# A change to a kernel

A Trainium2 kernel in raw Bass. Each change is traced through the code before it is run; then its result is given, and at the end why.

## The inputs

From the reference program:

~~~python
D_MODEL = 1024
BATCH = 1
SEQ = 1024
DEPTH = 1
DEC_BATCH = 1
DEC_SEQ = 4096
PAST_LEN = 128
GRID_W = 64
D_MIX = D_MODEL
NA_HEAD_DIM = 64
NA_HEADS = (D_MIX // 2) // NA_HEAD_DIM
NA_WIDTH = NA_HEADS * NA_HEAD_DIM
NA_WIN_H = 8
NA_WIN_W = 16
NA_QBLK = 16
NA_KBLK = 32
RET_HEAD_DIM = 128
RET_HEADS = (D_MIX // 2) // RET_HEAD_DIM
RET_WIDTH = RET_HEADS * RET_HEAD_DIM
RET_CHUNK = 128
ROPE_BASE = 10000.0
NORM_EPS = 1e-6
IN_WIDTH = 4 * NA_WIDTH + 4 * RET_WIDTH
kernel_name = 'hybrid_na_retention_encoder'
_drawn_inputs = setup_inputs
def setup_inputs(seed: int = 0) -> dict:
    key = jax.random.key(seed)
    ks = jax.random.split(key, 16)
    f32 = jnp.float32
    base = jnp.log(-jnp.log1p(-(2.0 ** (-5.0 - jnp.arange(RET_HEADS, dtype=f32)))))
    return {
        'x_prompt': jax.random.normal(ks[0], (BATCH, SEQ, D_MODEL), f32),
        'x_sample': jax.random.normal(ks[1], (DEC_BATCH, DEC_SEQ, D_MODEL), f32),
        'c_prompt': jax.random.normal(ks[2], (BATCH, D_MODEL), f32),
        'c_sample': jax.random.normal(ks[3], (DEC_BATCH, D_MODEL), f32),
        'norm_gain': 1.0 + 0.02 * jax.random.normal(ks[4], (DEPTH, D_MODEL), f32),
        'w_ada': 0.5 * D_MODEL ** -0.5 * jax.random.normal(ks[5], (DEPTH, D_MODEL, 3 * D_MODEL), f32),
        'b_ada': 0.02 * jax.random.normal(ks[6], (DEPTH, 3 * D_MODEL), f32),
        'w_in': D_MODEL ** -0.5 * jax.random.normal(ks[7], (DEPTH, D_MODEL, IN_WIDTH), f32),
        'na_q_gain': 1.0 + 0.02 * jax.random.normal(ks[8], (DEPTH, NA_HEAD_DIM), f32),
        'na_k_gain': 1.0 + 0.02 * jax.random.normal(ks[9], (DEPTH, NA_HEAD_DIM), f32),
        'na_rpb': 0.02 * jax.random.normal(ks[10], (DEPTH, NA_HEADS, 2 * NA_WIN_H - 1, 2 * NA_WIN_W - 1), f32),
        'ret_decay_f': base[None] + 0.01 * jax.random.normal(ks[11], (DEPTH, RET_HEADS), f32),
        'ret_decay_b': base[None] + 0.01 * jax.random.normal(ks[12], (DEPTH, RET_HEADS), f32),
        'ret_out_gain': 1.0 + 0.02 * jax.random.normal(ks[13], (DEPTH, RET_HEADS, RET_HEAD_DIM), f32),
        'w_out': D_MIX ** -0.5 * jax.random.normal(ks[14], (DEPTH, D_MIX, D_MODEL), f32),
    }
def setup_inputs(seed=0):
    import zlib
    import numpy as np
    out = dict(_drawn_inputs(seed))
    spreads = {}
    factors = {'norm_gain': 8.0,
     'b_ada': 3.763,
     'na_q_gain': 8.0,
     'na_k_gain': 8.0,
     'na_rpb': 8.0,
     'ret_out_gain': 8.0}
    for name, (base, spread) in spreads.items():
        noise = np.random.default_rng([zlib.crc32(name.encode()), seed]).standard_normal(out[name].shape)
        drawn = base * np.exp(spread * noise) if base else spread * noise
        out[name] = __import__('jax').numpy.asarray(drawn.astype(out[name].dtype))
    for name, factor in factors.items():
        out[name] = (out[name] * factor).astype(out[name].dtype)
    return out
~~~

## The kernel

This version passes the check below. Parts that the changes do not touch are left out, as marked.

~~~python
from contextlib import ExitStack
import concourse.bass as bass
import numpy as np
from concourse import mybir
F32 = mybir.dt.float32
F32R = mybir.dt.float32r
BF16 = mybir.dt.bfloat16
ALU = mybir.AluOpType
ACT = mybir.ActivationFunctionType
AX = mybir.AxisListType
P = 128
D = 1024
KB = D // P
T_SAMPLE, T_PROMPT = 4096, 1024
T = T_SAMPLE + T_PROMPT
TILES = T // P
PAIRS = TILES // 2
HALF = D // 2
NH, NHD = 8, 64
# ... lines 20 to 23 left out
QR, QC = 8, 16
KR, KC = 15, 32
KEYS = KR * KC
WIN_H, WIN_W = 8, 16
NDR, NDC = 2 * WIN_H - 1, 2 * WIN_W - 1
MASKED = 1.0e30
# ... lines 30 to 33 left out
STRIPS = (
# ... lines 35 to 38 left out
GH = 4
GW = GH * NHD
def at_least(eng, sem, count):
    if isinstance(count, int) and count <= 0:
        return
    eng.wait_ge(sem, count)
def apart(passed):
    def wait_apart(eng, sem, count):
        at_least(eng, sem, count)
        if not isinstance(count, int):
            eng.sem_inc(passed, 1)
# ... lines 50 to 55 left out
def modulation_stage(nc, cT, w_ada, b_ada, norm_gain, rpb, ident, modx, exps, gate_rows,
                     bias_rows):
    with ExitStack() as ctx:
        sb = lambda n, s, d=F32: ctx.enter_context(nc.sbuf_tensor(n, s, d))
        sem = lambda n: ctx.enter_context(nc.semaphore(n))
# ... lines 61 to 73 left out
        small_in, ada_in = sem("small_in"), [sem(f"ada_in{k}") for k in range(KB)]
# ... lines 75 to 79 left out
        def _(sp):
            sp.dma_start(cond[:], cT).then_inc(small_in, 16)
            sp.dma_start(b_rows[0:1, :], b_ada).then_inc(small_in, 16)
            sp.dma_start(b_rows[1:2, :], b_ada).then_inc(small_in, 16)
            sp.dma_start(gain[:], norm_gain).then_inc(small_in, 16)
            sp.dma_start(rpb_rows[:], rpb).then_inc(small_in, 16)
            for k in range(KB):
                sp.dma_start(ada[:, k, :], w_ada[k * P:(k + 1) * P, :]).then_inc(ada_in[k], 16)
            wait_apart(sp, spread_made, 6)
            for k in range(3):
                sp.dma_start(bias_rows[:, k].rearrange("c hd x -> hd c x"), spread[:, k]).then_inc(mod_stored, 16)
            wait_apart(sp, mod_made, 6)
            sp.dma_start(gate_rows, mod[:, 2 * D:3 * D]).then_inc(mod_stored, 16)
            wait_apart(sp, mod_stored, 64)
        @block.gpsimd
        def _(pool):
            nc.gpsimd.memset(ident[:], 0.0).then_inc(ident_made, 1)
# ... lines 97 to 99 left out
            nc.gpsimd.memset(exps[:], -0.5).then_inc(ident_made, 1)
        @block.scalar
        def _(act):
# ... lines 103 to 105 left out
        def _(dve):
            nc.vector.memset(spread[:], MASKED).then_inc(spread_made, 1)
# ... lines 108 to 125 left out
            for n in range(6):
                nc.vector.tensor_tensor(mod[:, 512 * n:512 * (n + 1)], banks[n][0:2, :],
                                        b_rows[:, 512 * n:512 * (n + 1)], ALU.add).then_inc(mod_made, 1)
# ... lines 129 to 138 left out
            nc.vector.tensor_copy(modx[:, t_s:TILES, :],
                                  one_seq[:, 1:2, :].to_broadcast([P, TILES - t_s, 16])).then_inc(modx_made, 1)
        @block.tensor
        def _(pe):
            pe.wait_ge(silu_made, 1)
            for k in range(KB):
                pe.wait_ge(ada_in[k], 16)
                for n in range(6):
                    last = nc.tensor.matmul(banks[n][0:2, :], silu_c[:, k, :], ada[:, k, 512 * n:512 * (n + 1)],
                                            start=(k == 0), stop=(k == KB - 1))
            last.then_inc(mod_summed, 1)
            pe.wait_ge(ident_made, 2)
            pe.wait_ge(mod_made, 6)
# ... lines 152 to 157 stand in the diff
        sem = lambda n: ctx.enter_context(nc.semaphore(f"{tag}_{n}"))
        self.nc, self.x_tiles, self.w, self.modx, self.ident = nc, x_tiles, w, modx, ident
        self.half, self.reverse = half_eps, reverse
        self.w_hi, self.w_lo = sb("w_hi", [P, KB, 4 * HALF], F32R), sb("w_lo", [P, KB, 4 * HALF], F32R)
        self.x = sb("x", [P, 2, D])
        self.h_full = sb("h_full", [P, D])
        self.h_hi, self.h_lo = sb("h_hi", [P, 2, KB, P], F32R), sb("h_lo", [P, 2, KB, P], F32R)
        self.junk = sb("junk", [P, D], BF16)
        self.work = sb("work", [P, 4096])
        self.x_stat = sb("x_stat", [P, 4])
        self.mod_now = sb("mod_now", [P, 2, 16])
        self.turn_banks = [ctx.enter_context(nc.psum_tensor(f"{tag}_turn{j}", [P, 4, P], F32)) for j in range(2)]
        self.wait_apart = apart(sem("passed"))
        self.x_in = [sem("x_in0"), sem("x_in1")]
        self.w_in = [sem("w_in0"), sem("w_in1")]
        self.w_hi_made, self.w_lo_made = sem("w_hi_made"), sem("w_lo_made")
        self.x_squared, self.x_mean, self.x_rstd = sem("x_squared"), sem("x_mean"), sem("x_rstd")
        self.x_normed, self.x_turned, self.mod_placed = sem("x_normed"), sem("x_turned"), sem("mod_placed")
        self.h_modulated, self.h_hi_made, self.h_split = sem("h_modulated"), sem("h_hi_made"), sem("h_split")
        self.projected = sem("projected")
    def tile(self, s):
        return TILES - 1 - s if self.reverse else s
    def load_x(self, sp, s, par):
        self.wait_apart(sp, self.x_normed, s - 1)
        sp.dma_start(self.x[:, par, :], self.x_tiles[self.tile(s)]).then_inc(self.x_in[par], 16)
    def load_w(self, sp):
        for k in range(KB):
            if k >= 2:
                self.wait_apart(sp, self.w_lo_made, k - 1)
            sp.dma_start(self.work[:, 2048 * (k % 2):2048 * (k % 2 + 1)],
                         self.w[k * P:(k + 1) * P, :]).then_inc(self.w_in[k % 2], 16)
    def split_w_hi(self, act, k):
        act.wait_ge(self.w_in[k % 2], 16 * (k // 2 + 1))
        self.nc.scalar.activation(self.w_hi[:, k, :], self.work[:, 2048 * (k % 2):2048 * (k % 2 + 1)],
                                  ACT.Copy).then_inc(self.w_hi_made, 1)
    def split_w_lo(self, dve, k):
        dve.wait_ge(self.w_hi_made, k + 1)
        self.nc.vector.tensor_tensor(self.w_lo[:, k, :], self.work[:, 2048 * (k % 2):2048 * (k % 2 + 1)],
                                     self.w_hi[:, k, :].bitcast(F32), ALU.subtract).then_inc(self.w_lo_made, 1)
# ... lines 197 to 201 left out
    def mean_x(self, dve, s):
        dve.wait_ge(self.x_squared, s + 1)
        self.nc.vector.tensor_scalar(self.x_stat[:, 1:2], self.x_stat[:, 0:1], 1.0 / D, EPS, ALU.mult,
                                     ALU.add).then_inc(self.x_mean, 1)
# ... lines 206 to 234 left out
    def split_h(self, dve, s, par):
        dve.wait_ge(self.h_modulated, s + 1)
        at_least(dve, self.projected, 4 * (s - 1))
        hi = self.h_hi[:, par].rearrange("p k t -> p (k t)")
        lo = self.h_lo[:, par].rearrange("p k t -> p (k t)")
        self.nc.vector.tensor_copy(hi, self.h_full[:]).then_inc(self.h_hi_made, 1)
        dve.wait_ge(self.h_hi_made, s + 1)
        self.nc.vector.tensor_tensor(lo, self.h_full[:], hi.bitcast(F32), ALU.subtract).then_inc(self.h_split, 1)
    def project(self, pe, s, par, n, bank):
# ... lines 244 to 246 left out
        for k in range(KB):
            if isinstance(s, int) and s == 0 and n == 0:
                pe.wait_ge(self.w_lo_made, k + 1)
# ... lines 250 to 253 left out
def attention_in_stage(nc, x_tiles, w, gains, modx, ident, exps, qT_d, kT_d, vg_d):
    with ExitStack() as ctx:
        f = Front(nc, ctx, "a", x_tiles, w, modx, ident, exps, False)
        sb = lambda n, s, d=F32: ctx.enter_context(nc.sbuf_tensor(n, s, d))
        sem = lambda n: ctx.enter_context(nc.semaphore(n))
        gain = sb("qk_gain", [P, 2])
# ... lines 260 to 275 left out
        def _(sp):
# ... lines 277 to 280 left out
            def store_vg(t, par):
                wait_apart(sp, vg_made, 2 * t + 2)
                sp.dma_start(vg_d[t], vg[:, par, :]).then_inc(vg_stored[par], 16)
            def store_qk(i):
                tokens = bass.ds(i * 2 * P, 2 * P)
                wait_apart(sp, k_split, 4 * i + 4)
                for odd in range(2):
# ... lines 288 to 290 left out
                    for part in range(2):
                        sp.dma_start(kT_d.rearrange("d (j x) t -> d j x t", x=2)
                                     [part * NHD:(part + 1) * NHD, :, odd, tokens],
                                     k_parts[rows, part].bitcast(F32)).then_inc(qk_stored, 16)
            def body(i, last):
                for par in range(2):
                    t = 2 * i + par
                    if not last:
                        f.load_x(sp, t + 2, par)
                    store_vg(t, par)
                store_qk(i)
# ... lines 302 to 306 left out
        def _(pool):
# ... lines 308 to 310 left out
            def body(i, last):
                for par in range(2):
                    t = 2 * i + par
                    for a in range(2):
                        wait_apart(pool, meaned, 2 * t + a + 1)
                        nc.gpsimd.tensor_tensor(stat[:, 2, a, :], stat[:, 1, a, :], exps[:, 0:NH],
                                                ALU.pow).then_inc(rstd_made, 1)
                    if not (last and par == 1):
                        f.place_mod(pool, t + 1, 1 - par)
                    if not last:
                        f.rstd_x(pool, t + 2)
            over_pairs(pool, body)
        @block.scalar
        def _(act):
# ... lines 325 to 329 left out
            def body(i, last):
                for par in range(2):
                    t = 2 * i + par
                    for a in range(2):
                        act.wait_ge(f.projected, 4 * t + a + 1)
                        at_least(act, summed, 2 * t + a - 1)
                        nc.scalar.activation(squares[:, a, :], banks[a][:], ACT.Square).then_inc(squared, 1)
                    if not (last and par == 1):
                        f.modulate(act, t + 1, 1 - par)
                    act.wait_ge(f.projected, 4 * t + 3)
                    at_least(act, vg_stored[par], 16 * i)
                    nc.scalar.activation(vg[:, par, 0:HALF], banks[2][:], ACT.Copy).then_inc(vg_made, 1)
                    if not last:
                        f.square_x(act, t + 2, par, i + 1)
                    act.wait_ge(f.projected, 4 * t + 4)
                    nc.scalar.activation(vg[:, par, HALF:D], banks[3][:], ACT.Silu).then_inc(vg_made, 1)
            over_pairs(act, body)
        @block.vector
        def _(dve):
# ... lines 349 to 385 left out
            def body(i, last):
                for par in range(2):
                    t = 2 * i + par
                    norm_heads(t, 0)
                    norm_heads(t, 1)
                    if not (last and par == 1):
                        f.split_h(dve, t + 1, 1 - par)
                    if not last:
                        f.mean_x(dve, t + 2)
                        f.norm_x(dve, t + 2, par)
                    heads_out(i, t, par, 0)
                    heads_out(i, t, par, 1)
                    split_k(t, par)
            over_pairs(dve, body)
        @block.tensor
        def _(pe):
# ... lines 402 to 408 left out
            def body(i, last):
                for par in range(2):
                    t = 2 * i + par
                    for n in range(4):
                        if n < 2:
                            at_least(pe, qk_normed, 2 * t + n - 1)
                        else:
                            at_least(pe, vg_made, 2 * t + n - 3)
                        f.project(pe, t, par, n, banks[n][:])
                        if n == 1 and not (last and par == 1):
                            f.turn_x(pe, t + 1)
                        if n == 2:
                            turn_heads(t, 0)
                    turn_heads(t, 1)
            over_pairs(pe, body)
def retention_in_stage(nc, x_tiles, w, decays, rope, modx, ident, exps, part_d, qf_d, kv_d, gate_d):
    with ExitStack() as ctx:
        f = Front(nc, ctx, "r", x_tiles, w, modx, ident, exps, True)
        sb = lambda n, s, d=F32: ctx.enter_context(nc.sbuf_tensor(n, s, d))
        sem = lambda n: ctx.enter_context(nc.semaphore(n))
        raw = f.work[:, 0:1024].rearrange("p (a n) -> p a n", a=2)
# ... lines 430 to 440 left out
        part = sb("part", [P, HALF])
# ... lines 442 to 452 left out
        decay_in, lg_made, pos_made = sem("decay_in"), sem("lg_made"), sem("pos_made")
# ... lines 454 to 466 left out
        def _(sp):
# ... lines 468 to 480 left out
            def body(i, last):
                for par in range(2):
                    s = 2 * i + par
                    if not last:
                        f.load_x(sp, s + 2, par)
                    if not (isinstance(i, int) and s == 0):
                        store_late(s - 1)
                    wait_apart(sp, q_decayed, 2 * s + 1)
                    sp.dma_start(qf_d[f.tile(s)], q_dec[:, 0]).then_inc(qf_stored, 16)
                    wait_apart(sp, gate_made, s + 1)
                    sp.dma_start(gate_d[f.tile(s)], gate).then_inc(gate_stored, 16)
                    if not last:
                        load_cs(s + 2, par)
# ... lines 494 to 498 left out
        def _(pool):
# ... lines 500 to 512 left out
            def body(i, last):
                for par in range(2):
                    s = 2 * i + par
                    if not (last and par == 1):
                        f.place_mod(pool, s + 1, 1 - par)
                    if not last:
                        f.rstd_x(pool, s + 2)
            over_pairs(pool, body)
        @block.scalar
        def _(act):
# ... lines 523 to 541 left out
            def body(i, last):
                for par in range(2):
# ... lines 544 to 554 left out
                    nc.scalar.activation(v, proj[0][:], ACT.Copy).then_inc(v_made, 1)
                    act.wait_ge(qk_turned, 2 * s + 1)
                    at_least(act, q_decayed, 2 * s)
                    nc.scalar.activation(turned[:, 0], qk_banks[0][:].rearrange("p h n -> p (h n)"),
                                         ACT.Copy).then_inc(turned_out, 1)
# ... lines 560 to 565 left out
                    nc.scalar.activation(turned[:, 1], qk_banks[1][:].rearrange("p h n -> p (h n)"),
                                         ACT.Copy).then_inc(turned_out, 1)
# ... lines 568 to 570 left out
        def _(dve):
            dve.wait_ge(lg_made, 1)
# ... lines 573 to 582 left out
            nc.vector.tensor_tensor(within[:].rearrange("p h n -> p (h n)"), weighted[:], part[:],
                                    ALU.subtract).then_inc(expo_made, 1)
# ... lines 585 to 600 left out
            def late(s, par):
# ... lines 602 to 607 left out
                if isinstance(s, int) and s == T_PROMPT // P - 1:
                    nc.vector.memset(state[:, par, 0:HALF // 2], 0.0).then_inc(state_decayed, 1)
                    dve.wait_ge(state_decayed, s + 1)
                    dve.wait_ge(kv_b_done, s + 1)
                    nc.vector.memset(state[:, par, HALF // 2:], 0.0).then_inc(state_made, 1)
# ... lines 613 to 620 left out
                nc.vector.tensor_tensor(state[:, par], state[:, par], kv_bank[:], ALU.add).then_inc(state_made, 1)
# ... lines 622 to 671 left out
        def _(pe):
# ... lines 673 to 731 left out
            over_pairs(pe, body)
            s = TILES - 1
            scores(s)
# ... lines 735 to 741 stand in the diff
        tables = sb("bias_tables", [P, 2, 3, GH, KEYS])
        k_strip = sb("k_strip", [P, 2, GH, KR * W], F32R)
        q_strip = sb("q_strip", [P, 2, GH, QR * W])
        q_block = sb("q_block", [P, 2, 2, GH, P], F32R)
        v_strip = sb("v_strip", [P, 2, W // 8, GW])
        out = sb("na_out", [P, 2, COLS, GW])
        biased = sb("biased", [P, 4, KEYS])
# ... lines 749 to 755 stand in the diff
        t_banks = [ctx.enter_context(nc.psum_tensor(f"t_bank{j}", [P, 4, P], F32)) for j in range(2)]
        o_banks = [ctx.enter_context(nc.psum_tensor(f"o_bank{j}", [P, 512], F32)) for j in range(2)]
        wait_apart = apart(sem("n_passed"))
        cleared, masked_placed = [sem("cleared0"), sem("cleared1")], sem("masked_placed")
# ... lines 760 to 766 left out
        G_BODIES = len(STRIPS) // 2
        BODIES = NH // GH * G_BODIES
        UNITS = 2 * COLS
        STEPS = UNITS * GH
# ... lines 771 to 774 left out
        def _(sp):
# ... lines 776 to 782 left out
            def load_pass(b, half):
                g, q0, k0 = rows_of(b, half)
                heads = slice(g * GH, (g + 1) * GH)
                wait_apart(sp, scored, STEPS * b + HALF_STEPS * (half - 1))
                sp.dma_start(k_strip[:, half].bitcast(F32), kT_d[:, heads, bass.ds(k0 * W, KR * W)]).then_inc(strip_in[half], 16)
                for rows in (slice(0, NHD), slice(NHD, P)):
                    sp.dma_start(q_strip[rows, half],
                                 qT_d[:, heads, bass.ds(q0 * W, QR * W)]).then_inc(strip_in[half], 16)
                wait_apart(sp, valued, STEPS * b + HALF_STEPS * (half - 1))
# ... lines 792 to 795 left out
            def store_pass(b, half):
                g, q0, _ = rows_of(b, half)
# ... lines 798 to 801 left out
            def fill(n):
                g, edge = FILLS[n]
                for r in range(QR):
# ... lines 805 to 810 left out
                    for k in range(3):
                        rows = bias_rows[:, k].rearrange("c (h r) x -> c h (r x)", h=NH)
                        sp.dma_start(tables[r * QC:(r + 1) * QC, n % 2, k, :, key0 * KC:(key0 + WIN_H) * KC],
                                     rows[:, g * GH:(g + 1) * GH, dr0 * KC:(dr0 + WIN_H) * KC]
# ... lines 815 to 823 stand in the diff
                    load_pass(b, half)
                    store_pass(b - 1, half)
            vg_rows = vg_d.rearrange("t (r w) n -> (t r) w n", w=W)
            na_rows = na_d.rearrange("t (r w) n -> (t r) w n", w=W)
            load_pass(0, 0)
# ... lines 829 to 835 stand in the diff
                if g > 0:
                    body(b0)
# ... lines 838 to 843 stand in the diff
                if g == 0:
                    refill(3, b0 + G_BODIES - 2)
            for half in range(2):
                store_pass(BODIES - 1, half)
            for half in range(2):
# ... lines 849 to 855 stand in the diff
                    wait_apart(pool, strip_in[half], 48 * (b + 1))
                wait_apart(pool, scored, STEPS * b + GH * (u - 1))
                src = q_strip[:, half].rearrange("p h (r w) -> p h r w", r=QR)[:, :, :, QC * n:QC * (n + 1)]
                hi, lo = (q_block[:, u % 2, j].rearrange("p h (r w) -> p h r w", r=QR) for j in range(2))
                nc.gpsimd.tensor_copy(hi, src).then_inc(q_placed, 1)
                wait_apart(pool, q_placed, 2 * (UNITS * b + u) + 1)
                nc.gpsimd.tensor_tensor(lo, src, hi.bitcast(F32), ALU.subtract).then_inc(q_placed, 1)
            def body(b):
                for u in range(UNITS):
                    place_q(b, u)
            place_q(0, 0)
            place_q(0, 1)
            nc.gpsimd.memset(tables[:, 1], MASKED).then_inc(cleared[1], 1)
# ... lines 869 to 873 left out
        def _(act):
            def exponentiate(b, j):
                act.wait_ge(biased_made, STEPS * b + j + 1)
# ... lines 877 to 879 left out
                nc.scalar.activation(probs[:, j % 4].rearrange("p (c r w) -> p c r w", r=KR, w=8),
                                     biased[:, j % 4].rearrange("p (r c w) -> p c r w", r=KR, w=8), ACT.Exp, scale=-1.0,
                                     bias=neg_max[:, j % 4:j % 4 + 1],
                                     accum_out=sums[:, j // GH % 4, j % GH:j % GH + 1]).then_inc(exped, 1)
            def take_out(b, j):
                act.wait_ge(probs_turned, STEPS * b + j + 1)
                at_least(act, valued, STEPS * b + j - 1)
# ... lines 887 to 900 stand in the diff
            def add_bias(b, slot, j):
                at_least(dve, exped, STEPS * b + j - 3)
                wait_apart(dve, scored, STEPS * b + j + 1)
                nc.vector.tensor_tensor_reduce(out=biased[:, j % 4, :], in0=s_banks[j % 4][:, 0:KEYS],
                                               in1=tables[:, slot, KIND[j // GH % COLS], j % GH, :], scale=1.0,
                                               scalar=3.0e38, op0=ALU.add, op1=ALU.min,
                                               accum_out=neg_max[:, j % 4:j % 4 + 1]).then_inc(biased_made, 1)
            def take_out(b, j):
                dve.wait_ge(probs_turned, STEPS * b + j + 1)
                at_least(dve, valued, STEPS * b + j - 1)
                nc.vector.tensor_copy(probs_T[0:GROUP_KEYS, 1], t_banks[1][0:GROUP_KEYS]).then_inc(turned_dve, 1)
            def scale_unit(b, u):
                n = UNITS * b + u + 1
                dve.wait_ge(valued, GH * n)
                nc.vector.reciprocal(inverse[:, u % 2, :], sums[:, u % 4, :]).then_inc(inverted, 1)
                dve.wait_ge(inverted, n)
                if u % COLS == 0:
                    at_least(dve, out_stored[u // COLS], 16 * QR * b)
                nc.vector.tensor_tensor(out[:, u // COLS % 2, u % COLS].rearrange("p (h d) -> p h d", h=GH),
# ... lines 920 to 932 stand in the diff
                dve.wait_ge(tables_in[n0], 48 * QR)
                body(b0, n0 % 2, g == 0)
                dve.wait_ge(tables_in[n0 + 1], 48 * QR)
# ... lines 936 to 942 stand in the diff
        @block.tensor
        def _(pe):
            def score(b, j):
                u, h = j // GH, j % GH
# ... lines 947 to 957 left out
            def turn(b, j):
                pe.wait_ge(exped, STEPS * b + j + 1)
# ... lines 960 to 964 left out
            def value(b, j):
                u, h = j // GH, j % GH
                pe.wait_ge(turned_act if j % 2 == 0 else turned_dve, STEPS // 2 * b + j // 2 + 1)
# ... lines 968 to 980 left out
            def body(b, last):
                for k in range(STEPS):
                    if k + 3 < STEPS:
                        score(b, k + 3)
                    elif not last:
                        score(b + 1, k + 3 - STEPS)
                    if k + 1 < STEPS:
                        turn(b, k + 1)
                    elif not last:
                        turn(b + 1, 0)
                    value(b, k)
            body(0, False)
            with pe.Fori(1, BODIES - 1) as b:
                body(b, False)
            body(BODIES - 1, True)
def out_stage(nc, x_tiles, w_out, ret_gain, gate_rows, decays, na_d, vg_d, part_d, qf_d, kv_d, gate_d, ident, exps, y_tiles):
# ... lines 997 to 1004 stand in the diff
        out_gate = sb("out_gate", [P, 2, D])
        x = sb("x", [P, 2, D])
        part, qf, kv, gate, na_gate = (sb(n, [P, 2, HALF]) for n in ("part", "qf", "kv", "gate", "na_gate"))
        mix = sb("mix", [P, 2, D])
        state = sb("state_f", [P, 2, HALF])
        total = sb("total", [P, HALF])
        squares = sb("squares", [P, HALF])
        stat = sb("stat", [P, 3, RH])
        m_hi, m_lo = sb("m_hi", [P, 2, KB, P], F32R), sb("m_lo", [P, 2, KB, P], F32R)
        y = sb("y", [P, 2, D])
        cross_bank = ctx.enter_context(nc.psum_tensor("o_cross", [P, 512], F32))
# ... lines 1016 to 1023 stand in the diff
        gained, normed, mixed, mix_turned = sem("gained"), sem("normed"), sem("mixed"), sem("mix_turned")
        hi_made, lo_made, projected, scaled, added = sem("hi_made"), sem("lo_made"), sem("projected"), sem("scaled"), sem("added")
        y_stored = [sem("y_stored0"), sem("y_stored1")]
        block = ctx.enter_context(nc.Block())
        @block.sync
        def _(sp):
            def load_tile(t, par):
                wait_apart(sp, mixed, t - 1)
# ... lines 1032 to 1034 left out
                sp.dma_start(mix[:, par, 0:HALF], na_d[t]).then_inc(tile_in[par], 16)
                sp.dma_start(na_gate[:, par], vg_d[t][:, HALF:D]).then_inc(tile_in[par], 16)
            def load_x(t, par):
                wait_apart(sp, added, t - 1)
                sp.dma_start(x[:, par], x_tiles[t]).then_inc(x_in[par], 16)
            def store_y(t, par):
                wait_apart(sp, added, t + 1)
                sp.dma_start(y_tiles[t], y[:, par]).then_inc(y_stored[par], 16)
            sp.dma_start(lg[:], decays.partition_broadcast(P)).then_inc(const_in, 16)
            sp.dma_start(gain[:], ret_gain.partition_broadcast(P)).then_inc(const_in, 16)
            for s in range(2):
# ... lines 1046 to 1055 stand in the diff
                for par in range(2):
                    t = 2 * i + par
                    if not last:
                        load_tile(t + 2, par)
                    store_y(t, par)
                    if not last:
                        load_x(t + 2, par)
# ... lines 1063 to 1072 stand in the diff
                wait_apart(pool, tile_in[par], 96 * (i + 1))
                nc.gpsimd.tensor_tensor(gate[:, par], gate[:, par], gain[:], ALU.mult)
                nc.gpsimd.tensor_tensor(mix[:, par, 0:HALF], mix[:, par, 0:HALF], na_gate[:, par],
                                        ALU.mult).then_inc(gained, 1)
# ... lines 1077 to 1087 stand in the diff
            act.wait_ge(const_in, 64)
            nc.scalar.activation(lg[:], lg[:], ACT.Exp).then_inc(lg_made, 1)
            act.wait_ge(lg_made, 2)
            nc.scalar.activation(chunk_decay[:], lg[:, 0:RH], ACT.Exp, scale=float(C)).then_inc(decay_made, 1)
            def square(t):
                act.wait_ge(totalled, t + 1)
                at_least(act, summed, t)
                nc.scalar.activation(squares[:], total[:], ACT.Square).then_inc(squared, 1)
            def high(t, par):
                act.wait_ge(mix_turned, t + 1)
                at_least(act, projected, 2 * (t - 1))
                for j in range(2):
                    last = nc.scalar.activation(m_hi[:, par, 4 * j:4 * j + 4].rearrange("p k t -> p (k t)"),
# ... lines 1101 to 1116 stand in the diff
            dve.wait_ge(lg_made, 1)
            nc.vector.tensor_scalar(lg[:], lg[:], -1.0, None, ALU.mult).then_inc(lg_made, 1)
            nc.vector.memset(state[:, 1], 0.0).then_inc(state_made, 1)
            def carry(t, par, i):
                dve.wait_ge(tile_in[par], 96 * (i + 1))
                dve.wait_ge(state_made, t + 1)
                at_least(dve, crossed, t)
                if isinstance(t, int) and t == T_SAMPLE // P - 1:
                    nc.vector.memset(state[:, par], 0.0).then_inc(state_made, 1)
                    return
                for h in range(RH):
                    cols = slice(h * RHD, (h + 1) * RHD)
                    last = nc.vector.scalar_tensor_tensor(out=state[:, par, cols], in0=state[:, 1 - par, cols],
# ... lines 1130 to 1144 stand in the diff
                for h in range(RH):
                    cols = slice(h * RHD, (h + 1) * RHD)
                    last = nc.vector.scalar_tensor_tensor(out=mix[:, par, HALF + h * RHD:HALF + (h + 1) * RHD],
                                                          in0=total[:, cols], scalar=stat[:, 2, h:h + 1],
                                                          in1=gate[:, par, cols], op0=ALU.mult, op1=ALU.mult)
                last.then_inc(mixed, 1)
            def low(t, par):
                dve.wait_ge(hi_made, t + 1)
                for j in range(2):
                    hi = m_hi[:, par, 4 * j:4 * j + 4].bitcast(F32)
                    last = nc.vector.tensor_tensor(m_lo[:, par, 4 * j:4 * j + 4], turn_banks[j][:], hi, ALU.subtract)
                last.then_inc(lo_made, 1)
# ... lines 1157 to 1163 left out
            def add_x(t, par, i):
                dve.wait_ge(x_in[par], 16 * (i + 1))
                dve.wait_ge(scaled, 2 * t + 2)
                nc.vector.tensor_tensor(y[:, par], y[:, par], x[:, par], ALU.add).then_inc(added, 1)
# ... lines 1168 to 1190 stand in the diff
            body(0, False, 0)
            with dve.Fori(1, seam - 2) as i:
                body(i, False, 0)
            body(seam - 2, False, 0)
            body(seam - 1, False, 0)
            with dve.Fori(seam, PAIRS - 1) as i:
# ... lines 1197 to 1199 left out
        def _(pe):
            def cross(t, par, i):
                pe.wait_ge(state_made, t + 1)
                pe.wait_ge(tile_in[par], 96 * (i + 1))
                at_least(pe, totalled, t)
                for h in range(RH):
                    cols = slice(h * C, (h + 1) * C)
                    last = nc.tensor.matmul(cross_bank[:, cols], qf[:, par, cols], state[:, 1 - par, cols],
                                            start=True, stop=True)
                last.then_inc(crossed, 1)
            def turn(t, par):
                pe.wait_ge(mixed, t + 1)
                at_least(pe, lo_made, t)
                for k in range(KB):
                    last = nc.tensor.transpose(turn_banks[k // 4][:, k % 4, :], mix[:, par, k * P:(k + 1) * P],
                                               ident[:])
                last.then_inc(mix_turned, 1)
            def project(t, par, n):
# ... lines 1218 to 1248 stand in the diff
        qT_d = dram("qT_d", (NHD, NH, T))
# ... lines 1250 to 1264 stand in the diff
    inv = np.float32(10000.0) ** (-np.arange(half, dtype=np.float32) / np.float32(half))
    pos = np.concatenate([np.arange(T_SAMPLE), np.arange(T_PROMPT)]).astype(np.float32)
    angle = pos[:, None] * inv[None, :]
    return np.stack([np.cos(angle), np.sin(angle)], axis=1).astype(np.float32).reshape(TILES, P, 2, half)
def kernel(x_prompt, x_sample, c_prompt, c_sample, norm_gain, w_ada, b_ada, w_in, na_q_gain, na_k_gain, na_rpb,
           ret_decay_f, ret_decay_b, ret_out_gain, w_out):
# ... lines 1271 to 1273 left out
    arrays = {
# ... lines 1275 to 1280 left out
        "qk_gain": np.stack([np.tile(np.asarray(g)[0], 2) for g in (na_q_gain, na_k_gain)], axis=1),
# ... lines 1282 to 1295 left out
~~~

## The check

Each version is built for the chip and then run in the instruction-level simulator with its race detector on. The run must end, and the outputs must be finite and agree with the reference within bounds. A version can fail by a data race, a semaphore race, a deadlock, NaN or inf, wrong values, a read of memory that it has not written, or a refusal by the build. The simulator fills memory that was never written with NaN and refuses most reads of bytes that still belong to an earlier tile.

## Change 1, to the kernel above

~~~diff
--- before.py
+++ after.py
@@ -152,6 +152,24 @@
             for j in range(16):
                 last = nc.tensor.transpose(cols_bank[:, j, :], mod[:, j * P:(j + 1) * P], ident[0:2, 0:2])
             last.then_inc(cols_turned, 1)
+class Weights:
+    def __init__(self, nc, ctx, tag, w, width):
+        self.nc, self.w = nc, w
+        with nc.sbuf_tensor(f"{tag}_raw", [P, KB, width], F32) as self.raw:
+            pass
+        self.lo, self.hi = (ctx.enter_context(nc.sbuf_tensor(f"{tag}_{n}", [P, KB, width], F32R)) for n in ("lo", "hi"))
+        self.landed = [ctx.enter_context(nc.semaphore(f"{tag}_landed{j}")) for j in range(2)]
+        self.hi_made, self.lo_made = (ctx.enter_context(nc.semaphore(f"{tag}_{n}")) for n in ("hi_made", "lo_made"))
+    def load(self, sp, k):
+        at_least(sp, self.landed[k % 2], 16 * (k // 2))
+        sp.dma_start(self.raw[:, k], self.w[k * P:(k + 1) * P, :]).then_inc(self.landed[k % 2], 16)
+    def make_hi(self, act, k):
+        act.wait_ge(self.landed[k % 2], 16 * (k // 2 + 1))
+        self.nc.scalar.activation(self.hi[:, k], self.raw[:, k], ACT.Copy).then_inc(self.hi_made, 1)
+    def make_lo(self, dve, k):
+        dve.wait_ge(self.hi_made, k + 1)
+        self.nc.vector.tensor_tensor(self.lo[:, k], self.raw[:, k], self.hi[:, k].bitcast(F32),
+                                     ALU.subtract).then_inc(self.lo_made, 1)
 class Front:
     def __init__(self, nc, ctx, tag, x_tiles, w, modx, ident, half_eps, reverse):
         sb = lambda n, s, d=F32: ctx.enter_context(nc.sbuf_tensor(f"{tag}_{n}", s, d))
@@ -735,7 +753,7 @@
             key_values(s, 1, kv_b_done)
             key_values(s, 0, kv_f_done)
             outputs(s, 1)
-def attention_stage(nc, qT_d, kT_d, vg_d, bias_rows, ident, na_d):
+def attention_stage(nc, qT_d, kT_d, vg_d, bias_rows, ident, masked_d, w_out, na_d):
     with ExitStack() as ctx:
         sb = lambda n, s, d=F32: ctx.enter_context(nc.sbuf_tensor(n, s, d))
         sem = lambda n: ctx.enter_context(nc.semaphore(n))
@@ -749,7 +767,6 @@
         probs = sb("probs", [P, 4, KEYS])
         probs_T = sb("probs_T", [P, 2, 4, P])
         neg_max = sb("neg_max", [P, 4])
-        masked = sb("masked", [P, KEYS])
         sums = sb("sums", [P, 4, GH])
         inverse = sb("inverse", [P, 2, GH])
         s_banks = [ctx.enter_context(nc.psum_tensor(f"s_bank{j}", [P, 512], F32)) for j in range(4)]
@@ -815,9 +832,8 @@
                                      ).then_inc(tables_in[n], 16)
             def refill(n, b):
                 wait_apart(sp, biased_made, STEPS * (b + 1))
-                sp.dma_start(tables[:, n % 2].rearrange("p k h n -> p (k h) n"),
-                             masked[:].unsqueeze(1).to_broadcast([P, 3 * GH, KEYS])).then_inc(masked_placed, 16)
-                wait_apart(sp, masked_placed, 16 * (n - 1))
+                sp.dma_start(tables[:, n % 2], masked_d).then_inc(masked_placed, 16)
+                wait_apart(sp, masked_placed, 16 * n)
                 fill(n)
             def body(b):
                 for half in range(2):
@@ -829,7 +845,9 @@
             wait_apart(sp, cleared[0], 1)
             fill(0)
             load_pass(0, 1)
-            wait_apart(sp, cleared[1], 2)
+            wait_apart(sp, cleared[1], 1)
+            sp.dma_start(masked_d, tables[:, 1]).then_inc(masked_placed, 16)
+            wait_apart(sp, masked_placed, 16)
             fill(1)
             for g in range(NH // GH):
                 b0, b_group = g * G_BODIES, g
@@ -838,6 +856,9 @@
                     refill(3 * g + 1, b0 - 1)
                 body(b0 + 1)
                 refill(3 * g + 2, b0)
+                if g > 0:
+                    for k in range(KB):
+                        w_out.load(sp, k)
                 with sp.Fori(b0 + 2, b0 + G_BODIES - 1) as b:
                     body(b)
                 body(b0 + G_BODIES - 1)
@@ -849,7 +870,6 @@
                 wait_apart(sp, out_stored[half], 16 * QR * BODIES)
         @block.gpsimd
         def _(pool):
-            nc.gpsimd.memset(masked[:], MASKED).then_inc(cleared[1], 1)
             def place_q(b, u):
                 half, n = u // COLS, u % COLS
                 if n == 0:
@@ -887,14 +907,17 @@
                 nc.scalar.activation(probs_T[0:GROUP_KEYS, 0].rearrange("p c q -> p (c q)"),
                                      t_banks[0][0:GROUP_KEYS].rearrange("p c q -> p (c q)"),
                                      ACT.Copy).then_inc(turned_act, 1)
-            def body(b):
+            def body(b, first=False, last=False):
                 for k in range(STEPS):
-                    if k % 2 == 0 and not (k < 2 and isinstance(b, int)):
+                    if k % 2 == 0 and not (first and k < 2):
                         take_out(b, k - 2)
                     exponentiate(b, k)
-            body(0)
-            with act.Fori(1, BODIES) as b:
+                    if last and k % (STEPS // KB) == 1:
+                        w_out.make_hi(act, k // (STEPS // KB))
+            body(0, first=True)
+            with act.Fori(1, BODIES - 1) as b:
                 body(b)
+            body(BODIES - 1, last=True)
             take_out(BODIES, -2)
         @block.vector
         def _(dve):
@@ -920,13 +943,15 @@
                                         o_banks[u % 2][:, 0:GW].rearrange("p (h d) -> p h d", h=GH),
                                         inverse[:, u % 2, :].unsqueeze(2).to_broadcast([P, GH, NHD]),
                                         ALU.mult).then_inc(scaled, 1)
-            def body(b, slot, first=False):
+            def body(b, slot, first=False, last=False):
                 for k in range(STEPS):
                     if k % 2 == 1 and not (first and k < 2):
                         take_out(b, k - 2)
                     add_bias(b, slot, k)
                     if k % GH == 0 and not (first and k < 2 * GH):
                         scale_unit(b, k // GH - 2)
+                    if last and k % (STEPS // KB) == 2:
+                        w_out.make_lo(dve, k // (STEPS // KB))
             nc.vector.memset(tables[:, 0], MASKED).then_inc(cleared[0], 1)
             for g in range(NH // GH):
                 b0, n0 = g * G_BODIES, 3 * g
@@ -936,7 +961,7 @@
                 with dve.Fori(b0 + 1, b0 + G_BODIES - 1) as b:
                     body(b, (n0 + 1) % 2)
                 dve.wait_ge(tables_in[n0 + 2], 48 * QR)
-                body(b0 + G_BODIES - 1, n0 % 2)
+                body(b0 + G_BODIES - 1, n0 % 2, last=g > 0)
             take_out(BODIES, -1)
             scale_unit(BODIES, -2)
             scale_unit(BODIES, -1)
@@ -997,8 +1022,6 @@
     with ExitStack() as ctx:
         sb = lambda n, s, d=F32: ctx.enter_context(nc.sbuf_tensor(f"o_{n}", s, d))
         sem = lambda n: ctx.enter_context(nc.semaphore(f"o_{n}"))
-        w_hi, w_lo = sb("w_hi", [P, KB, D], F32R), sb("w_lo", [P, KB, D], F32R)
-        w_raw = sb("w_raw", [P, 2, D])
         lg = sb("lg", [P, 2 * RH])
         chunk_decay = sb("chunk_decay", [P, RH])
         gain = sb("gain", [P, HALF])
@@ -1016,8 +1039,7 @@
         turn_banks = [ctx.enter_context(nc.psum_tensor(f"o_turn{j}", [P, 4, P], F32)) for j in range(2)]
         banks = [ctx.enter_context(nc.psum_tensor(f"o_proj{j}", [P, 512], F32)) for j in range(4)]
         wait_apart = apart(sem("passed"))
-        const_in, w_in = sem("const_in"), [sem("w_in0"), sem("w_in1")]
-        w_hi_made, w_lo_made, lg_made, decay_made = sem("w_hi_made"), sem("w_lo_made"), sem("lg_made"), sem("decay_made")
+        const_in, lg_made, decay_made = sem("const_in"), sem("lg_made"), sem("decay_made")
         tile_in, x_in = [sem("tile_in0"), sem("tile_in1")], [sem("x_in0"), sem("x_in1")]
         state_decayed, state_made, crossed = sem("state_decayed"), sem("state_made"), sem("crossed")
         totalled, squared, summed, meaned, rstd_made = sem("totalled"), sem("squared"), sem("summed"), sem("meaned"), sem("rstd")
@@ -1046,10 +1068,6 @@
                 sp.dma_start(out_gate[:, s], gate_rows[s].partition_broadcast(P)).then_inc(const_in, 16)
             load_tile(0, 0)
             load_tile(1, 1)
-            for k in range(KB):
-                if k >= 2:
-                    wait_apart(sp, w_lo_made, k - 1)
-                sp.dma_start(w_raw[:, k % 2], w_out[k * P:(k + 1) * P, :]).then_inc(w_in[k % 2], 16)
             load_x(0, 0)
             load_x(1, 1)
             def body(i, last):
@@ -1063,10 +1081,6 @@
             over_pairs(sp, body)
             for par in range(2):
                 wait_apart(sp, y_stored[par], 16 * PAIRS)
-        def ahead(body, i, last):
-            body(2 * i + 1, 1, i)
-            if not last:
-                body(2 * i + 2, 0, i + 1)
         @block.gpsimd
         def _(pool):
             def gate_and_rstd(t, par, i):
@@ -1077,11 +1091,9 @@
                 wait_apart(pool, meaned, t + 1)
                 nc.gpsimd.tensor_tensor(stat[:, 2, :], stat[:, 1, :], exps[:, 0:RH], ALU.pow).then_inc(rstd_made, 1)
             wait_apart(pool, const_in, 64)
-            gate_and_rstd(0, 0, 0)
             def body(i, last):
-                gate_and_rstd(2 * i + 1, 1, i)
-                if not last:
-                    gate_and_rstd(2 * i + 2, 0, i + 1)
+                for par in range(2):
+                    gate_and_rstd(2 * i + par, par, i)
             over_pairs(pool, body)
         @block.scalar
         def _(act):
@@ -1101,16 +1113,15 @@
                                                 turn_banks[j][:].rearrange("p k t -> p (k t)"), ACT.Copy)
                 last.then_inc(hi_made, 1)
             square(0)
-            for k in range(KB):
-                act.wait_ge(w_in[k % 2], 16 * (k // 2 + 1))
-                nc.scalar.activation(w_hi[:, k, :], w_raw[:, k % 2], ACT.Copy).then_inc(w_hi_made, 1)
+            square(1)
             high(0, 0)
             def body(i, last):
-                square(2 * i + 1)
-                high(2 * i + 1, 1)
-                if not last:
-                    square(2 * i + 2)
-                    high(2 * i + 2, 0)
+                for par in range(2):
+                    t = 2 * i + par
+                    if not last:
+                        square(t + 2)
+                    if not (last and par == 1):
+                        high(t + 1, 1 - par)
             over_pairs(act, body)
         @block.vector
         def _(dve):
@@ -1130,15 +1141,18 @@
                                                           scalar=chunk_decay[:, h:h + 1], in1=kv[:, par, cols],
                                                           op0=ALU.mult, op1=ALU.add)
                 last.then_inc(state_made, 1)
+            def total_up(t, par):
+                dve.wait_ge(crossed, t + 1)
+                at_least(dve, mixed, t)
+                nc.vector.tensor_tensor(total[:], cross_bank[:], part[:, par], ALU.add).then_inc(totalled, 1)
             def norm(t, par):
-                dve.wait_ge(crossed, t + 1)
-                nc.vector.tensor_tensor(total[:], cross_bank[:], part[:, par], ALU.add).then_inc(totalled, 1)
                 dve.wait_ge(squared, t + 1)
                 nc.vector.tensor_reduce(stat[:, 0, :], squares[:].rearrange("p (h d) -> p h d", h=RH), AX.X,
                                         ALU.add).then_inc(summed, 1)
                 dve.wait_ge(summed, t + 1)
                 nc.vector.tensor_scalar(stat[:, 1, :], stat[:, 0, :], 1.0 / RHD, EPS, ALU.mult,
                                         ALU.add).then_inc(meaned, 1)
+            def mix_up(t, par):
                 dve.wait_ge(rstd_made, t + 1)
                 at_least(dve, mix_turned, t - 1)
                 dve.wait_ge(gained, t + 1)
@@ -1168,23 +1182,25 @@
             dve.wait_ge(decay_made, 1)
             dve.wait_ge(const_in, 64)
             carry(0, 0, 0)
-            norm(0, 0)
             carry(1, 1, 0)
-            for k in range(KB):
-                dve.wait_ge(w_hi_made, k + 1)
-                nc.vector.tensor_tensor(w_lo[:, k, :], w_raw[:, k % 2], w_hi[:, k, :].bitcast(F32),
-                                        ALU.subtract).then_inc(w_lo_made, 1)
+            for t in range(2):
+                total_up(t, t)
+                norm(t, t)
+                mix_up(t, t)
             low(0, 0)
             def body(i, last, seq):
                 for par in range(2):
                     t = 2 * i + par
-                    if not (last and par == 1):
-                        norm(t + 1, 1 - par)
-                        if not last:
-                            carry(t + 2, par, i + 1)
+                    if not last:
+                        carry(t + 2, par, i + 1)
                     scale(t, par, 0, seq, i)
+                    if not last:
+                        total_up(t + 2, par)
                     if not (last and par == 1):
                         low(t + 1, 1 - par)
+                    if not last:
+                        norm(t + 2, par)
+                        mix_up(t + 2, par)
                     scale(t, par, 1, seq, i)
                     add_x(t, par, i)
             seam = T_SAMPLE // P // 2
@@ -1218,31 +1234,28 @@
                 pe.wait_ge(lo_made, t + 1)
                 at_least(pe, scaled, 2 * (t - 2) + n + 1)
                 for k in range(KB):
-                    if isinstance(t, int) and t == 0 and n == 0:
-                        pe.wait_ge(w_lo_made, k + 1)
-                    for j, (m, w) in enumerate([(m_hi, w_hi), (m_hi, w_lo), (m_lo, w_hi)]):
+                    for j, (m, w) in enumerate([(m_hi, w_out.hi), (m_hi, w_out.lo), (m_lo, w_out.hi)]):
                         last = nc.tensor.matmul(banks[2 * par + n][:], m[:, par, k, :], w[:, k, n * 512:(n + 1) * 512],
                                                 start=(k == 0 and j == 0), stop=(k == KB - 1 and j == 2))
                 last.then_inc(projected, 1)
             cross(0, 0, 0)
+            cross(1, 1, 0)
             turn(0, 0)
-            cross(1, 1, 0)
             def body(i, last):
                 for par in range(2):
                     t = 2 * i + par
                     project(t, par, 0)
+                    if not last:
+                        cross(t + 2, par, i + 1)
                     if not (last and par == 1):
                         turn(t + 1, 1 - par)
                     project(t, par, 1)
-                    if not last:
-                        cross(t + 2, par, i + 1)
             over_pairs(pe, body)
 def build(nc, a, y):
     dram = lambda n, s: nc.dram_tensor(n, s, F32, kind="Internal").ap()
     with ExitStack() as ctx:
         sb = lambda n, s: ctx.enter_context(nc.sbuf_tensor(n, s, F32))
         ident = sb("ident", [P, P])
-        modx = sb("modx", [P, TILES, 16])
         exps = sb("minus_half", [P, NH])
         gate_rows = dram("gate_rows", (2, D))
         bias_rows = dram("bias_rows", (QC, 3, NH * NDR, KC))
@@ -1250,15 +1263,18 @@
         kT_d = dram("kT_d", (P, NH, T))
         vg_d = dram("vg_d", (TILES, P, D))
         na_d = dram("na_d", (TILES, P, HALF))
+        masked_d = dram("masked_d", (P, 3, GH, KEYS))
         part_d, qf_d, kv_d, rg_d = (dram(n, (TILES, P, HALF)) for n in ("part_d", "qf_d", "kv_d", "rg_d"))
         x_tiles, y_tiles = a["x"], y
-        modulation_stage(nc, a["cT"], a["w_ada"], a["b_ada"], a["norm_gain"], a["rpb"], ident, modx, exps, gate_rows,
-                         bias_rows)
-        attention_in_stage(nc, x_tiles, a["w_in"][:, 0:4 * HALF], a["qk_gain"], modx, ident, exps, qT_d, kT_d, vg_d)
-        retention_in_stage(nc, x_tiles, a["w_in"][:, 4 * HALF:8 * HALF], a["decays"], a["rope"], modx, ident, exps,
-                           part_d, qf_d, kv_d, rg_d)
-        attention_stage(nc, qT_d, kT_d, vg_d, bias_rows, ident, na_d)
-        out_stage(nc, x_tiles, a["w_out"], a["ret_gain"], gate_rows, a["decays"], na_d, vg_d, part_d, qf_d, kv_d, rg_d,
+        with nc.sbuf_tensor("modx", [P, TILES, 16], F32) as modx:
+            modulation_stage(nc, a["cT"], a["w_ada"], a["b_ada"], a["norm_gain"], a["rpb"], ident, modx, exps,
+                             gate_rows, bias_rows)
+            attention_in_stage(nc, x_tiles, a["w_in"][:, 0:4 * HALF], a["qk_gain"], modx, ident, exps, qT_d, kT_d, vg_d)
+            retention_in_stage(nc, x_tiles, a["w_in"][:, 4 * HALF:8 * HALF], a["decays"], a["rope"], modx, ident, exps,
+                               part_d, qf_d, kv_d, rg_d)
+        w_out = Weights(nc, ctx, "w_out", a["w_out"], D)
+        attention_stage(nc, qT_d, kT_d, vg_d, bias_rows, ident, masked_d, w_out, na_d)
+        out_stage(nc, x_tiles, w_out, a["ret_gain"], gate_rows, a["decays"], na_d, vg_d, part_d, qf_d, kv_d, rg_d,
                   ident, exps, y_tiles)
 def rope_table():
     half = RHD // 2
~~~

### Trace

1. Hunks in order.
 - `Weights` is new: `raw`, `lo`, `hi` (each [P, 8, 1024], 32768 B a partition), semaphores `landed[2]`, `hi_made`, `lo_made`.
 - `attention_stage` drops the `masked` tile (1920 B). `masked_d` in DRAM replaces it, and the `masked_placed` and `cleared[1]` counts change.
 - SP loads `w_out` in group 1. ACT and DVE split it in the last body, and ACT's last body leaves the Fori.
 - `out_stage` loses its weight tiles, loads and waits. Pool's loop and the ACT, DVE and PE orders are recast, with `norm` split into `total_up`, `norm`, `mix_up`.
 - `build` scopes `modx` to three stages and makes `w_out` before attention.

2. `with nc.sbuf_tensor(...) as self.raw: pass` frees the bytes at once, so `raw` shares them with the next allocation. The tuple makes `lo` first, of equal size, so `lo[:, k]` falls on `raw[:, k]` and `hi` follows. Does the alias lose data? ACT reads `raw[:, k]` into `hi`. DVE waits `hi_made >= k + 1` and writes `lo` over `raw` in place, element on element. By the Trainium skill's VectorE page `tensor_tensor` has no 2-port mode, so the hazard of a split access pattern does not arise, and the overlap here is exact in any case. Slice k+1 is elsewhere. `hi_made` closes the ACT-read against DVE-write question.

3. Load semaphores: k=0,1 issue with no wait; k=2 waits `landed[0] >= 16`, k=7 waits `landed[1] >= 48`. Only one DMA per semaphore is in flight, so 16 partial increments cannot mix. ACT waits 16*(k//2+1): for k=7, 64. Consistent.

4. Space is close, so bytes per partition in attention (COLS = 4):
 - tables 2*3*4*480*4 = 46080; k_strip 2*4*960*4 = 30720; q_strip 16384; q_block 8192; v_strip 2*8*256*4 = 16384; out 8192; biased 7680; probs 7680; probs_T 4096; neg_max 16, sums 64, inverse 32. Sum 145520.
 - `lo` and `hi` add 65536, `ident` 512, `exps` 32: 211600.
 - The SBUF page gives 224 KiB less 16 KiB, about 208 KiB. About 1,200 B remain; rounding the one 16 B tile to 32 B changes nothing. With `masked` (1920) and `modx` (2560) still present it would not fit, and both are gone. Out stage holds the same 64 KiB as before and loses 8 KiB of `w_raw`.

5. Does anyone read `modx` after its scope? Its users are the three stages inside the `with`. Reuse of its bytes by `raw` begins in the attention block, after the earlier stage's Block has ended. What Block does at its end is not printed; the verdict assumes the stage boundary orders the engines.

6. `masked_d`: Pool's `memset(tables[:, 1], MASKED)` raises `cleared[1]` to 1. The second raiser, the `masked` memset, was removed, and the wait fell from 2 to 1. SP then stores `tables[:, 1]` ([P, 3, GH, KEYS], same shape), waits `masked_placed >= 16`, and only then `fill(1)` overwrites. Refills run n = 2, 3, 4, 5; the counter after each is 32, 48, 64, 80, equal to `16 * n`. The old form was 16*(n-1), so one store more is accounted for. `masked_d` is written before the first read, with a completion wait between.

7. Attention tail for deadlock (STEPS = 32, STEPS//KB = 4). ACT does `make_hi(m)` at k = 4m+1, DVE `make_lo(m)` at k = 4m+2. Before ACT reaches it, exponentiate(4m+1) needs `add_bias` 4m+1, earlier on DVE. ACT's take_out(4m-2) needs value(4m-4), unit m-1, whose bank was last drained by `scale_unit(m-3)`; DVE has already issued through m-2. From DVE, PE's score(4m) needs only old `biased_made`, and turn(4m-2) needs an `exped` that ACT has given. So DVE's wait on `hi_made` cannot ring back. SP's loads come after `refill(5, b0)`, needing only body b0's biases. No cycle in the printed lines; lines 877 to 879 are unseen.

8. ACT's `first` flag: formerly `isinstance(b, int)` skipped take_out at k < 2. The last body is now an int b; with `first=False` it does `take_out(b, -2)`, as the Fori trip did. The right skip remains for body 0 only.

9. Out stage prologue. DVE: carry(0) raises `state_made` to 2; carry(1) needs `crossed >= 1`, from cross(0), which needs only the memset's count of 1. PE's cross(1) needs `totalled >= 1`, which total_up(0) gives after carry(1). norm(0) needs square(0); mix_up(0) needs Pool tile 0; then `mixed` is 1. total_up(1), square(1), Pool tile 1 follow. turn(0) then needs `mixed >= 1`, high(0) `mix_turned >= 1`, low(0) `hi_made >= 1`. All are met.

10. General t. DVE: carry(t+2), scale(t,0), total_up(t+2), low(t+1), norm, mix_up(t+2), scale(t,1). PE: project(t,0), cross(t+2), turn(t+1), project(t,1). cross(t+2) needs `state_made` t+3, reached by carry(t+1), and `totalled` t+2. ACT's square(t+2) needs total_up(t+2), placed before low(t+1); high(t+1) then needs `mix_turned` t+2. SP's load_tile(t+2) needs `mixed` t+1 and sits behind store_y(t-1), whose `added` t came before. At t=0: 1, 3, 2 are all reached. No ring.

11. Single buffers, now running two tiles ahead. `total`: is it overwritten while mix_up(t-1) or ACT reads it? `at_least(dve, mixed, t)` in `total_up` closes both, since mix_up follows the `squared` wait. `stat[:, 2]`: Pool writes t+1 after `meaned` t+2, which follows that same wait. `stat[:, 1]`: rewritten only after `rstd_made`. `squares`: `at_least(act, summed, t)`. `cross_bank`: `totalled`. `mix[:, par, HALF:]`: `mix_turned >= t - 1`. `turn_banks`: turn waits `lo_made`; high and low are serial. State half par: carry(t) waits `crossed >= t`, covering cross(t-1).

12. Reloading `mix[:, par, 0:HALF]` against turn(t-2): `load_tile` shows `mixed`, and lines 1032 to 1034 are left out. The printed lines do not decide it, and the diff leaves them untouched.

13. Seam and end: carry(31) is called from i = 14, par 1, a literal `body(seam - 2, ...)`, so the memset branch is taken. The last total_up is 39 at t = 37; Pool makes 40; ACT squares 0 and 1, then 2 to 39. PE's removed `w_lo_made` waits are replaced by the stage boundary.

14. Weighing: no certain fault. The riskiest new access is `lo` written over `raw`, closed by `dve.wait_ge(self.hi_made, k + 1)`; the closest margin is about 1,200 B of SBUF. The forecast is a pass.

Verdict before the run: it passes the check (chance of passing: 82 in 100).

### Result

The version passed the check.

## Why change 1 passed

A near version deadlocked:

~~~text
DeadlockException: Deadlock detected!
simulate(): machine quiescent with 7 timeline(s) still parked — deadlock:
  Core 0: ACT waits for SP, SP waits for DVE, DVE waits for ACT.
  The program has branches, so an instruction said to be still to come may never run.
  Core 0: ACT is stuck at I-5996 (Activation, kernel.py:168): w_out_landed0 (Sem195) is 0 and must be >= 16. SP I-5400 (DMACopy, kernel.py:165) would add 16, but comes 8 instructions after I-5392, where SP is stuck; 3 more instructions would add to it.
[cut]
~~~

From that version to this one:

~~~diff
--- before.py
+++ after.py
@@ -857,4 +857,7 @@
                 body(b0 + 1)
                 refill(3 * g + 2, b0)
+                if g > 0:
+                    for k in range(KB):
+                        w_out.load(sp, k)
                 with sp.Fori(b0 + 2, b0 + G_BODIES - 1) as b:
                     body(b)
@@ -862,7 +865,4 @@
                 if g == 0:
                     refill(3, b0 + G_BODIES - 2)
-                else:
-                    for k in range(KB):
-                        w_out.load(sp, k)
             for half in range(2):
                 store_pass(BODIES - 1, half)
~~~

The break point is where SP issues the `w_out` loads. In the last body ACT waits on them at k = 1: `act.wait_ge(self.landed[k % 2], 16 * (k // 2 + 1))`, 16 for slice 0.

The near version put them after `body(b0 + G_BODIES - 1)`, whose last call is `store_pass(b - 1, 1)`. Its wait is left out; likely it needs the previous body's last unit. DVE scales that unit by `scale_unit(b, -1)` at k = 4 of the last body, but at k = 2 it meets `make_lo(0)`, which waits `hi_made >= 1` from ACT. The ring is the message's: ACT on SP, SP on DVE, DVE on ACT. It names `w_out_landed0` at 0, needing 16, with SP stuck 8 instructions before the load. That fits the store's QR = 8 DMAs; the SP and DVE waits themselves are not printed.

Here the loads stand before `with sp.Fori(b0 + 2, b0 + G_BODIES - 1) as b:`. Every printed SP wait ahead of them needs only table clears, DMAs or bodies before the last one, and in those bodies neither ACT nor DVE touches `w_out`. The rule comes from the code and message: an in-order queue must issue a load before any wait that needs work which the consuming engines issue after their own wait on that load.

On a chip. No chip run of this version is shown, and a pass in the simulator leaves that open.

The trace in hindsight. The forecast was right. Step 7 decided it, by placing the loads early. One phrase there is false: "needing only body b0's biases". `body(b0 + 1)` also stands ahead, with `load_pass(b0 + 1, 1)` waiting `scored` at STEPS * (b0 + 1) and `store_pass(b0, 1)`, which likely needs `scale_unit(b0 + 1, -1)` at k = 4 of body b0 + 1. No ring follows, because the `w_out` work starts in the last body. The step did not test the later placement that deadlocks. Step 9 says that cross(0) "needs only the memset's count of 1"; `cross` also waits `tile_in[par]` at 96, which SP's first `load_tile` meets, so its conclusion stands.

Steps 5 and 13 guessed that the stage boundary orders the engines, step 2 that `lo` falls on `raw`; the pass supports both. The margin of about 1,200 B in step 4 recounts, and the build accepted it. Step 12 and parts of 7 rested on left-out lines.

To carry over. When loads for a later stage are prefetched through an in-order queue, list every wait ahead of them on that queue. Check that none needs work which the consuming engines issue after their own wait on those loads.
